# A change to a kernel

A Trainium2 kernel in raw Bass. Each change is traced through the code before it is run; then its result is given, and at the end why.

## The inputs

From the reference program:

~~~python
D_MODEL = 1024
BATCH = 1
SEQ = 512
DEPTH = 1
CTX_LEN = 256
GRID_W = 64
NORM_EPS = 1e-6
RW_HEAD = 64
RW_HEADS = D_MODEL // RW_HEAD
RW_DIM = RW_HEADS * RW_HEAD
RW_DECAY_LORA = 64
RW_AAA_LORA = 64
RW_GATE_LORA = 128
RW_GN_EPS = 64e-5
RW_COLS = 3 * RW_DIM + 2 * RW_DECAY_LORA + 2 * RW_AAA_LORA + RW_GATE_LORA
RW_SPLITS = (RW_DIM, 2 * RW_DIM, 3 * RW_DIM, 3 * RW_DIM + 2 * RW_DECAY_LORA, 3 * RW_DIM + 2 * RW_DECAY_LORA + 2 * RW_AAA_LORA)
SSM_DIM = 2 * D_MODEL
SSM_HEAD = 64
SSM_HEADS = SSM_DIM // SSM_HEAD
SSM_GROUPS = 4
SSM_HPG = SSM_HEADS // SSM_GROUPS
SSM_STATE = 128
SSM_CONV = 5
SSM_CHUNK = 128
SSM_BC = SSM_GROUPS * SSM_STATE
SSM_CONV_DIM = SSM_DIM + 2 * SSM_BC
SSM_COLS = SSM_DIM + SSM_CONV_DIM + 2 * SSM_HEADS
GATE_COLS = 2 * D_MODEL
N_IN = RW_COLS + SSM_COLS + GATE_COLS
IN_SPLITS = (RW_COLS, RW_COLS + SSM_COLS)
N_EXPERTS = 16
EXPERT_FF = 1024
EC_CAPACITY = 2
F32 = jnp.float32
DEPTH_2 = 2
N_MIXERS = 2
N_HGRN_LAYERS = DEPTH_2 // 2
def setup_inputs(seed=0):
    out = dict(first_inputs(seed))
    for name, value in second_inputs(seed + 1).items():
        if name != "x":
            out[name + "_2"] = value
    return out
def setup_inputs(seed=0):
    import zlib
    import numpy as np
    out = dict(_drawn_inputs(seed))
    spreads = {}
    factors = {'norm2_post': 8.0,
     'rw_w2': 3.039,
     'rw_a0': 3.124,
     'rw_ln_w': 6.165,
     'rw_ln_b': 5.531,
     'ssm_conv_b': 2.825,
     'ssm_d': 4.442,
     'ssm_norm': 4.393,
     'ctx_2': 3.279,
     'norm1_g_2': 4.995,
     'norm2_g_2': 2.816,
     'attn_q_gain_2': 8.0,
     'attn_k_gain_2': 8.0,
     'attn_sink_2': 8.0,
     'hgrn_o_gain_2': 8.0,
     'hgrn_lb_logits_2': 6.599,
     'ffn_conv_b_2': 8.0}
    for name, (base, spread) in spreads.items():
        noise = np.random.default_rng([zlib.crc32(name.encode()), seed]).standard_normal(out[name].shape)
        drawn = base * np.exp(spread * noise) if base else spread * noise
        out[name] = jnp.asarray(drawn.astype(out[name].dtype))
    for name, factor in factors.items():
        out[name] = (out[name] * factor).astype(out[name].dtype)
    return out
~~~

## The kernel

This version passes the check below. Parts that the changes do not touch are left out, as marked.

~~~python
from contextlib import ExitStack
import numpy as np
import concourse.bass as bass
from concourse import mybir
F32 = mybir.dt.float32
F32R = mybir.dt.float32r
ALU = mybir.AluOpType
ACT = mybir.ActivationFunctionType
AX = mybir.AxisListType.X
P = 128
BANK = 512
class Stage(ExitStack):
# ... lines 13 to 29 left out
CH = 128
# ... lines 31 to 34 left out
def rwkv(nc, pt, loras, params, edges, consts, ya):
# ... lines 36 to 40 left out
    with Stage(nc) as ctx:
        def sb(n, shape, dt=F32):
            return ctx.enter_context(nc.sbuf_tensor(f"rw_{n}", shape, dt))
# ... lines 44 to 52 left out
        ident, blockones, centre = sb("ident", [P, CH]), sb("blockones", [P, CH]), sb("centre", [P, CH])
# ... lines 54 to 67 left out
        st, sf = sb("st", [P, 5, 2, CH]), sb("sf", [P, 2, CH])
# ... lines 69 to 71 left out
        big = ctx.enter_context(nc.psum_tensor("rw_big", [P, 8, BANK], F32))
# ... lines 73 to 101 left out
        const_in, edge_in, raw_in, par_in = sem("const_in"), sem("edge_in"), sem("raw_in"), sem("par_in")
        cleared, edge_shifted, edge_done, shifted, centre_done, bonus_done = (sem(n) for n in ("cleared", "edge_shifted", "edge_done", "shifted", "centre_done", "bonus_done"))
        sq_done, piece_ready, piece_done = (sem(n) for n in ("sq_done", "piece_ready", "piece_done"))
        rstd_done, run_ready, decays_done, ops_ready = (sem(n) for n in ("rstd_done", "run_ready", "decays_done", "ops_ready"))
        g_ready, g_masked, tr_ready, tr_copied, eye_done = (sem(n) for n in ("g_ready", "g_masked", "tr_ready", "tr_copied", "eye_done"))
        t_ready, t_copied, xx_ready, x_updated = (sem(n) for n in ("t_ready", "t_copied", "xx_ready", "x_updated"))
        pv_ready, pv_copied, wu_ready, wu_copied, post_ready, post_done = (sem(n) for n in ("pv_ready", "pv_copied", "wu_ready", "wu_copied", "post_ready", "post_done"))
        hop_ready, hop_done, y_ready, ys_done, cent_ready, yq_done = (sem(n) for n in ("hop_ready", "hop_done", "y_ready", "ys_done", "cent_ready", "yq_done"))
        var_ready, yr_done, cent_used, bg_ready, out_done, stored = (sem(n) for n in ("var_ready", "yr_done", "cent_used", "bg_ready", "out_done", "stored"))
# ... lines 111 to 118 left out
        with nc.Block() as block:
# ... lines 120 to 494 left out
            def _(pe):
# ... lines 496 to 524 left out
                def outputs(i):
                    pe.wait_ge(hop_done, 4 * i + 4)
                    for c in range(4):
                        for d in range(2):
                            n = ORDER[d].index(c)
                            last = pe.matmul(big[:, Y, c * CH:(c + 1) * CH], st[:, n - 1, d], ar[:, d, c, 1], start=False, stop=c == 3 and d == 1)
                    last.then_inc(y_ready, 1)
# ... lines 532 to 557 left out
                def products(i, c):
                    for d in range(2):
                        if c:
                            pe.wait_ge(g_masked, 24 * i + 4 * c - 2 + 2 * d)
                        width = 2 * CH if c < 4 else CH
# ... lines 563 to 720 left out
def ssm(nc, pt, dt_bias, a_log, d_skip, params, consts, u_out):
    with Stage(nc) as ctx:
        def sb(n, shape, dt=F32):
            return ctx.enter_context(nc.sbuf_tensor(f"ss_{n}", shape, dt))
# ... lines 725 to 727 left out
        ident, tri, ones, one = sb("ident", [P, CH]), sb("tri", [P, 2, CH]), sb("ones", [P, CH]), sb("one", [P, 1])
# ... lines 729 to 743 left out
        big = ctx.enter_context(nc.psum_tensor("ss_big", [P, 8, 512], F32))
# ... lines 745 to 752 left out
        S = {n: sem(n) for n in names}
        def heads(ap):
            return ap.rearrange("p (h n) -> p h n", n=64)
        def kind(k, c, d, g):
            return kinds[:, k, c, d, GH * g:GH * g + GH].unsqueeze(2).to_broadcast([P, GH, 64])
# ... lines 758 to 762 left out
        def tiles(g, pair):
# ... lines 764 to 770 left out
        with nc.Block() as block:
            @block.sync
            def _(sp):
# ... lines 774 to 783 left out
                for dst, src in ((bias[:], dt_bias), (alog[:], a_log), (ident[:], consts["ident"]), (tri[:], consts["tri"]), (ones[:], consts["ones"]),
                                 (skip[:], d_skip), (par[:].rearrange("p (g t) n -> p g t n", g=NG), params.rearrange("g p t n -> p g t n"))):
                    sp.dma_start(dst, src).then_inc(S["const_in"], 16)
# ... lines 787 to 790 left out
                for g in range(NG):
# ... lines 792 to 794 left out
                    sp.dma_start(u_out[g * 4:g * 4 + 4].rearrange("a p t -> p a t"), ez[:]).then_inc(S["stored"], 16)
                    if g + 1 < NG:
                        load_z(g + 1)
                sp.wait_ge(S["stored"], 16 * NG)
            @block.vector
            def _(dve):
# ... lines 801 to 808 left out
                def silu(g, pair):
                    dve.wait_ge(S["sig_done"], 3 * g + pair + 1)
                    dve.tensor_tensor(tiles(g, pair), tiles(g, pair), ex_tiles(pair), ALU.mult).then_inc(S["silu_done"], 1)
# ... lines 812 to 814 left out
                dve.wait_ge(S["const_in"], 112)
# ... lines 816 to 846 left out
                for g in range(NG):
                    more = g + 1 < NG
                    for s, (n, d) in enumerate(steps):
# ... lines 850 to 860 left out
                        if n >= 2:
# ... lines 862 to 865 left out
                            dve.tensor_tensor(heads(tmp[:, m % 2]), heads(big[:, INTER, :]), kind(ECUM, c, d, g), ALU.mult).then_inc(S["tmp_done"], 1)
# ... lines 867 to 891 left out
            def _(act):
# ... lines 893 to 901 left out
                def gate(g, pair):
# ... lines 903 to 905 left out
                    act.activation(ex_tiles(pair), tiles(g, pair), ACT.Sigmoid).then_inc(S["sig_done"], 1)
# ... lines 907 to 917 left out
                def y_copy(g, k):
                    c = (2, 1, 3, 0)[k]
                    act.wait_ge(S["tmp_used"], 8 * g + 4 + k + 1)
                    act.copy(ys[:, c], big[:, c, :]).then_inc(S["ys_copied"], 1)
# ... lines 922 to 944 left out
                for g in range(NG):
# ... lines 946 to 974 left out
                    if g:
                        act.wait_ge(S["stored"], 16 * g)
# ... lines 977 to 983 left out
            def _(pool):
                pool.wait_ge(S["kinds_done"], 2)
                for g in range(NG):
                    tok = lambda c: heads(xtok[:, g % 2, 512 * c:512 * c + 512])
                    pool.wait_ge(S["tr_copied"], TURNS * g + 6)
                    for s, (n, d) in enumerate(steps):
                        c = ORDER[d][n]
                        if n < 5:
# ... lines 992 to 994 left out
                            pool.tensor_tensor(heads(xw[:, i % 2]), tok(c), kind(WJ, c, d, g), ALU.mult).then_inc(S["xw_done"], 1)
                        if s < 4:
                            if 4 * g + s >= 2:
                                pool.wait_ge(S["skip_done"], 4 * g + s - 1)
                            pool.tensor_tensor(heads(xs[:, s % 2]), tok(s), skip[:, GH * g:GH * g + GH].unsqueeze(2).to_broadcast([P, GH, 64]), ALU.mult).then_inc(S["xs_done"], 1)
                        if s == 3:
                            pool.wait_ge(S["tr_copied"], TURNS * g + 7)
                        if n >= 2:
# ... lines 1003 to 1005 left out
                            pool.tensor_tensor(heads(xdt[:, m % 2]), tok(c), kind(DT, c, d, g), ALU.mult).then_inc(S["xdt_done"], 1)
                            for half in range(2):
                                b = 2 * m + half
                                pool.wait_ge(S["exp_done"], b + 1)
                                pool.tensor_tensor(seg[:, b % 4], seg[:, b % 4], cbt[:, g % 2, c].unsqueeze(1).to_broadcast([P, 4, CH]), ALU.mult).then_inc(S["g_done"], 1)
            @block.tensor
            def _(pe):
# ... lines 1013 to 1043 left out
                pe.wait_ge(S["const_in"], 112)
# ... lines 1045 to 1059 left out
                for g in range(NG):
                    more = g + 1 < NG
                    pe.wait_ge(S["tr_copied"], TURNS * g + TURNS)
                    for s, (n, d) in enumerate(steps):
# ... lines 1064 to 1070 left out
                        if s in (2, 3):
                            if g and s == 2:
                                pe.wait_ge(S["out_done"], g)
                            for t in (2 * s - 4, 2 * s - 3):
                                pe.wait_ge(S["xs_done"], 4 * g + t + 1)
                                pe.matmul(big[:, t, :], ident[:], xs[:, t % 2], start=True, stop=False).then_inc(S["skip_done"], 1)
# ... lines 1077 to 1079 left out
                        if n >= 2:
# ... lines 1081 to 1101 left out
                            pe.matmul(big[:, c, :], ident[:], tmp[:, m % 2], start=False, stop=j >= 4).then_inc(S["tmp_used"], 1)
# ... lines 1103 to 1132 left out
N_EXP, CAP = 16, 64
def kept_at(nc):
    return -(-nc.sbuf_base // 32) * 32
def moe(nc, ht, router, w1, w3, w2, consts, out):
    KH = KD // 2
    PAIRS = N_EXP // 2
    with Stage(nc) as ctx:
        def sb(n, shape, dt=F32):
            return ctx.enter_context(nc.sbuf_tensor(f"ex_{n}", shape, dt))
# ... lines 1142 to 1150 left out
        wr, ident = sb("wr", [P, KD, N_EXP]), sb("ident", [P, P])
        pick, slots, slot_of = sb("pick", [N_EXP, PAIRS, P]), sb("slots", [P, CAP]), sb("slot_of", [P, 1])
# ... lines 1153 to 1163 left out
        big = ctx.enter_context(nc.psum_tensor("ex_big", [P, 8, 512], F32))
        S = {n: ctx.sem(f"ro_{n}") for n in (
            "loaded logits maxed exped aff_done rows_ready slots_done cols_ready hot_done ht_ready ht_copied ht_split xe_ready xe_copied sel_ready sel_done").split()}
# ... lines 1167 to 1171 left out
        stored = sem("stored")
# ... lines 1173 to 1179 left out
        with nc.Block() as block:
            @block.sync
            def _(sp):
                sp.dma_start(ident[:], consts["ident"]).then_inc(S["loaded"], 16)
# ... lines 1184 to 1200 left out
            def _(pe):
# ... lines 1202 to 1290 left out
                pe.wait_ge(back_done, KD * (PAIRS - 1))
                pe.wait_ge(S["sel_done"], PAIRS)
# ... lines 1293 to 1295 left out
            def _(act):
                for n in range(8):
                    act.wait_ge(S["ht_ready"], n + 1)
                    act.copy(htok_hi[:, n // 2, (n % 2) * 512:(n % 2) * 512 + 512], big[:, 2 + n % 6, :]).then_inc(S["ht_copied"], 1)
                act.wait_ge(S["maxed"], 1)
                act.activation(aff[:], aff[:], ACT.Exp).then_inc(S["exped"], 1)
                def gathered(n):
                    half, k = n // KD, n % KD
                    act.wait_ge(S["xe_ready"], n + 1)
                    act.copy(xe[:, k, half * 512:half * 512 + 512], big[:, gather_bank(n), :]).then_inc(S["xe_copied"], 1)
                for n in range(KD):
                    gathered(n)
                for e in range(N_EXP):
# ... lines 1309 to 1319 left out
                    for half in range(2):
                        act.copy(ye[64 * par:64 * par + 64, pair % 2, half * 512:half * 512 + 512], big[64 * half:64 * half + 64, 6 + par, :]).then_inc(ye_done, 1)
            @block.vector
            def _(dve):
# ... lines 1324 to 1333 left out
                dve.drain().then_inc(S["maxed"], 1)
                dve.wait_ge(S["exped"], 1)
                dve.tensor_reduce(mx[:], aff[:], AX, ALU.add)
                dve.drain()
                dve.reciprocal(mx[:], mx[:])
                dve.drain()
                dve.tensor_tensor(aff[:], aff[:], mx[:].unsqueeze(2).to_broadcast([P, 4, N_EXP]), ALU.mult)
# ... lines 1341 to 1359 left out
                for half in range(2):
                    for t in range(4):
                        dve.tensor_tensor(onehot[:, half, t].rearrange("p (e c) -> p e c", c=CAP), slot_t[:, t, 8 * half:8 * half + 8].unsqueeze(2).to_broadcast([P, 8, CAP]),
                                                 slots[:].unsqueeze(1).to_broadcast([P, 8, CAP]), ALU.is_equal).then_inc(S["hot_done"], 1)
# ... lines 1364 to 1397 left out
                add_back(N_EXP, PAIRS - 1, range(KD))
            @block.gpsimd
            def _(pool):
                for d in range(0, KD, 2):
                    pool.wait_ge(back_done, KD * (PAIRS - 1) + d + 2)
                    pool.dma_start(out[d * P:(d + 2) * P, :].rearrange("(k p) t -> p k t", p=P), res[:, d:d + 2]).then_inc(stored, 16)
                pool.wait_ge(stored, 16 * KD // 2)
HQ, HD = 16, 64
ATT_SCALE = HD ** -0.5
def attention(nc, qkv, sinks, gains, consts, o_out):
    GROUPS, BLOCKS = 4, 6
    PLAN = [("pair", n) for n in range(3)] + [("sums_q", 0), ("sums_k", 0)] + [("pair", n) for n in range(3, 7)] + [("turn", 0)] + [("pair", n) for n in range(7, 12)]
    slots = [("sums_q", 0, 0), ("sums_k", 0, 0), ("turn", 0, 0)]
    for grp in range(GROUPS):
        for kind, n in PLAN:
            if kind == "pair":
                slots.append((kind, grp, n))
            elif grp + 1 < GROUPS:
                slots.append((kind, grp + 1, 0))
    PAIRS = 12
    N_PAIRS = GROUPS * PAIRS
    with Stage(nc) as ctx:
        def sb(n, shape, dt=F32):
            return ctx.enter_context(nc.sbuf_tensor(f"at_{n}", shape, dt))
        ident, blockones, turn = sb("ident", [P, CH]), sb("blockones", [P, CH]), sb("turn", [P, CH])
        cos, sin, mask = sb("cos", [P, LAT]), sb("sin", [P, LAT]), sb("mask", [P, 3 * CH])
        ident_r, mask_r = sb("ident_r", [P, CH], F32R), sb("mask_r", [P, 3 * CH], F32R)
        sink, nsink, gain, eps = sb("sink", [P, HQ]), sb("nsink", [P, HQ]), sb("gain", [P, 2]), sb("eps", [P, 1])
        x = sb("x", [P, 2, 3, TOK])
        v = sb("v", [HD, 2, TOK])
        sq, rstd = sb("sq", [P, 3, TOK]), sb("rstd", [P, 3, TOK])
# ... lines 1429 to 1441 stand in the diff
            return n // BLOCKS, n % BLOCKS
        def index(s):
            return slots[s][1] * PAIRS + slots[s][2]
        def kind(s):
            return slots[s][0] if 0 <= s < len(slots) else None
        def window(b):
            lo, hi = max(0, b - 1), min(3, b + 1)
            return (lo, hi) if b < 4 else (0, -1)
        def local(b):
            lo, hi = window(b)
            return (hi - lo + 1) * CH
        def width(b):
            return local(b) + 256
        def keys(b):
            lo, hi = window(b)
            return list(range(lo, hi + 1)) + [4, 5]
        def turns(b):
            tiles = 2 * len(keys(b))
            return [range(k, min(k + 4, tiles)) for k in range(0, tiles, 4)]
# ... lines 1461 to 1469 left out
        def scores_of(s):
            w = width(pair_of(s)[1])
            return region(s, 0, 2 * max(w, 512)).rearrange("p (h w) -> p h w", h=2)[:, :, 0:w]
        def probs(s):
            w = width(pair_of(s)[1])
            return p[:, index(s) % 3, 0:2 * w].rearrange("p (h w) -> p h w", h=2)
        def stat(s, a, b):
            return st[:, index(s) % 4, a:b]
        STEPS = range(-2, len(slots) + 1)
        with nc.Block() as block:
            @block.sync
            def _(sp):
                def load(g):
                    if g >= 2:
                        sp.wait_ge(S["scores"], PAIRS * (g - 1))
# ... lines 1485 to 1489 left out
                for dst, src in ((blockones[:], consts["blockones"]), (ident[:], consts["ident"]), (gain[:], gains), (turn[:], consts["turn"])):
                    sp.dma_start(dst, src).then_inc(S["first_in"], 16)
                for dst, src in ((cos[:], consts["cos"]), (sin[:], consts["sin"]), (mask[:], consts["window"]), (sink[:], sinks)):
                    sp.dma_start(dst, src).then_inc(S["const_in"], 16)
                load(1)
                for g in range(GROUPS):
                    if g + 2 < GROUPS:
                        load(g + 2)
                    sp.wait_ge(S["o_copied"], PAIRS * (g + 1))
                    sp.dma_start(o_out[g * 256:(g + 1) * 256, :].rearrange("(a p) t -> p a t", p=P), o[:, g % 2]).then_inc(S[f"stored{g % 2}"], 16)
                for half in range(2):
                    sp.wait_ge(S[f"stored{half}"], 8 * GROUPS)
            @block.vector
            def _(dve):
                def consts_prepared():
                    dve.wait_ge(S["first_in"], 64)
                    dve.wait_ge(S["const_in"], 64)
                    dve.tensor_copy(ident_r[:], ident[:])
                    dve.tensor_copy(mask_r[:], mask[:])
                    dve.tensor_scalar(nsink[:], sink[:], -1.0, None, ALU.mult)
                    dve.drain().then_inc(S["consts_done"], 1)
                def normalize(g):
                    dve.wait_ge(S["rstd_done"], g + 1)
                    for k in range(3):
                        dve.scalar_tensor_tensor(x[:, g % 2, k], x[:, g % 2, k], gain[:, k // 2:k // 2 + 1], rstd[:, k], ALU.mult, ALU.mult)
                    dve.drain().then_inc(S["normed"], 1)
                def rope(s):
                    g = slots[s][1]
                    dve.wait_ge(S["turn_ready"], g + 1)
                    turned = region(s, 0, 1536).rearrange("p (k n) -> p k n", k=3)
                    dve.tensor_tensor(sq[:, :, 0:LAT], turned, sin[:].unsqueeze(1).to_broadcast([P, 3, LAT]), ALU.mult)
                    dve.drain()
                    dve.wait_ge(S["cos_done"], g + 1)
                    dve.tensor_tensor(x[:, g % 2, :, 0:LAT], rstd[:, :, 0:LAT], sq[:, :, 0:LAT], ALU.add)
                    dve.drain().then_inc(S["roped"], 1)
                def maxima(s):
                    h0 = 4 * slots[s][1] + 2 * pair_of(s)[0]
                    dve.wait_ge(S["scores"], index(s) + 1)
                    dve.tensor_reduce(stat(s, 0, 2), scores_of(s), AX, ALU.max)
                    dve.drain()
                    dve.scalar_tensor_tensor(stat(s, 2, 4), stat(s, 0, 2), -ATT_SCALE, nsink[:, h0:h0 + 2], ALU.mult, ALU.min)
                    dve.drain()
                    dve.tensor_tensor(stat(s, 4, 6), stat(s, 2, 4), sink[:, h0:h0 + 2], ALU.add)
                    dve.drain().then_inc(S["maxed"], 1)
                def denominators(s):
# ... lines 1535 to 1542 stand in the diff
                    n = index(s)
                    tiles = turns(pair_of(s)[1])[k]
                    dve.wait_ge(S["pt_ready"], turned_until[n] + k + 1)
# ... lines 1546 to 1563 stand in the diff
                        normalize(slots[s][1])
            @block.scalar
            def _(act):
                def square(g):
                    act.wait_ge(S[f"head_in{g % 2}"], 64 * (g // 2 + 1))
                    if g:
                        act.wait_ge(S["roped"], g)
                    act.activation(sq[:], x[:, g % 2], ACT.Square)
                    act.drain().then_inc(S["squares"], 1)
                def logs(s):
                    k, g, _ = slots[s]
                    if k == "sums_q":
                        act.wait_ge(S["sums_ready"], 2 * g + 1)
                        act.activation(rstd[:, 0:2], region(s, 0, 1536).rearrange("p (k n) -> p k n", k=2), ACT.Ln, scale=1.0 / HD, bias=eps[:]).then_inc(S["rstd_logs"], 1)
                        return
                    act.wait_ge(S["sums_ready"], 2 * g + 2)
                    act.activation(rstd[:, 2], region(s, 0, TOK), ACT.Ln, scale=1.0 / HD, bias=eps[:])
                    act.copy(vt[:, g % 2].rearrange("p c n -> p (c n)"), region(s, 1024, 1408)).then_inc(S["vt_copied"], 1)
                    act.drain()
                    act.activation(rstd[:], rstd[:], ACT.Exp, scale=-0.5)
                    act.drain().then_inc(S["rstd_done"], 1)
                def exponentials(s):
                    n = index(s)
                    act.wait_ge(S["maxed"], n + 1)
                    if n >= 3:
                        act.wait_ge(S["pt_ready"], turned_until[n - 2])
                    for h in range(2):
                        act.activation(probs(s)[:, h], scores_of(s)[:, h], ACT.Exp, scale=ATT_SCALE, bias=stat(s, 2 + h, 3 + h), accum_out=stat(s, 8 + h, 9 + h))
                    act.activation(stat(s, 6, 8), stat(s, 4, 6), ACT.Exp)
                    act.drain().then_inc(S["exped"], 1)
                def copy_turned(s):
                    n = index(s)
# ... lines 1596 to 1609 stand in the diff
                    if kind(s) == "pair" and len(turns(pair_of(s)[1])) > 1:
                        copy_turned(s)
                    if kind(s + 2) == "pair":
                        exponentials(s + 2)
                        if slots[s + 2][2] == 1 and slots[s + 2][1] + 1 < GROUPS:
                            square(slots[s + 2][1] + 1)
# ... lines 1616 to 1636 stand in the diff
                        cosines(slots[s][1])
            @block.tensor
            def _(pe):
                def set_free(s):
                    if s < 0:
                        return
                    k, g, _ = slots[s]
                    if k == "pair":
                        pe.wait_ge(S["exped"], index(s) + 1)
                    elif k == "sums_q":
                        pe.wait_ge(S["rstd_logs"], g + 1)
                    elif k == "sums_k":
                        pe.wait_ge(S["vt_copied"], g + 1)
                    else:
                        pe.wait_ge(S["roped"], g + 1)
                def sums(s):
                    k, g, _ = slots[s]
                    if k == "sums_q":
                        pe.wait_ge(S["squares"], g + 1)
                        for n, a, b, at in ((0, 0, 512, 0), (0, 512, TOK, 512), (1, 0, 256, TOK), (1, 256, TOK, 1024)):
                            last = pe.matmul(region(s, at, at + b - a), blockones[:], sq[:, n, a:b], start=True, stop=True)
                    else:
                        for a, b in ((0, 512), (512, TOK)):
                            pe.matmul(region(s, a, b), blockones[:], sq[:, 2, a:b], start=True, stop=True)
                        for c in range(6):
                            last = pe.transpose(region(s, 1024 + c * HD, 1024 + (c + 1) * HD), v[:, g % 2, c * CH:(c + 1) * CH], ident[0:HD, 0:HD])
                    last.then_inc(S["sums_ready"], 1)
                def quarter_turn(s):
                    g = slots[s][1]
                    pe.wait_ge(S["normed"], g + 1)
                    for k in range(3):
                        last = pe.matmul(region(s, 512 * k, 512 * k + 512), turn[:], x[:, g % 2, k, 0:LAT], start=True, stop=True)
                    last.then_inc(S["turn_ready"], 1)
                def scores(s):
                    g = slots[s][1]
                    a, b = pair_of(s)
                    w, lw, lo = width(b), local(b), window(b)[0]
                    pe.wait_ge(S["roped"], g + 1)
                    pe.wait_ge(S["consts_done"], 1)
# ... lines 1676 to 1680 left out
                    if w > 512:
                        product(0, lw + CH, w, LAT + CH, True).then_inc(S["shared_done"], 1)
                    if lw:
# ... lines 1684 to 1687 left out
                        if w > 512:
                            pe.wait_ge(S["shared_done"], sum(1 for n in range(index(s) + 1) if width(n % BLOCKS) > 512))
                        product(1, 0, lw, lo * CH, False)
                    if w > 512:
                        product(0, lw, lw + CH, LAT, True)
                        last = product(1, lw, w, LAT, True)
                    else:
                        product(0, lw, w, LAT, True)
                        last = product(1, lw, w, LAT, True)
                    last.then_inc(S["scores"], 1)
                def produce(s):
                    k = kind(s)
                    if k is None:
                        return
                    set_free(s - 2)
                    if k == "pair":
                        scores(s)
                    elif k == "turn":
                        quarter_turn(s)
                    else:
                        sums(s)
                def turned(s, k):
# ... lines 1710 to 1716 stand in the diff
                        if by_act:
                            pe.wait_ge(S["pt_copied_act"], by_act)
                    for q, tile in enumerate(tiles):
                        last = pe.transpose(big[:, T_BANK, q * CH:(q + 1) * CH], p[:, n % 3, tile * CH:(tile + 1) * CH], ident[:])
                    last.then_inc(S["pt_ready"], 1)
                def values(s, first):
                    n = index(s)
                    g, b = n // PAIRS, pair_of(s)[1]
                    tiles = keys(b)
                    cut = (len(tiles) + 1) // 2
                    if first:
                        by_dve, by_act = copies_until(n + 1, 0)
                        pe.wait_ge(S["pt_copied"], by_dve)
# ... lines 1730 to 1736 stand in the diff
                                             start=(k == 0), stop=(k == len(tiles) - 1))
                    if not first:
                        last.then_inc(S["pv_ready"], 1)
                pe.wait_ge(S["first_in"], 64)
                for s in STEPS:
                    groups = len(turns(pair_of(s)[1])) if kind(s) == "pair" else 0
                    if groups:
                        turned(s, 0)
                    produce(s + 2)
                    if groups > 1:
                        turned(s, 1)
                    if kind(s - 1) == "pair":
                        values(s - 1, True)
                    if groups > 2:
                        turned(s, 2)
                    if kind(s - 1) == "pair":
                        values(s - 1, False)
# ... lines 1754 to 1757 left out
class WeightUnits:
    def __init__(self, ctx, name, units, slots, size):
        nc = ctx.nc
        self.units, self.slots = units, slots
        self.w_hi = [ctx.enter_context(nc.sbuf_tensor(f"{name}_w_hi{s}", [P, size], F32R)) for s in range(slots)]
        self.w_raw, self.w_lo = zip(*(raw_and_low(ctx, f"{name}_w{s}", [P, size]) for s in range(slots)))
        self.loaded = [ctx.sem(f"{name}_w_loaded{s}") for s in range(slots)]
        self.hi_done, self.ready, self.used = (ctx.sem(f"{name}_{n}") for n in ("w_hi_done", "w_ready", "w_used"))
    def view(self, tiles, u):
        k, n = self.units[u].shape[1:]
        return tiles[u % self.slots][:, 0:k * n].rearrange("p (k n) -> p k n", k=k)
    def load(self, sp, u):
        if u < len(self.units):
            if u >= self.slots:
                sp.wait_ge(self.used, u - self.slots + 1)
            sp.dma_start(self.view(self.w_raw, u), self.units[u]).then_inc(self.loaded[u % self.slots], 16)
    def hi_part(self, act, u):
        if u < len(self.units):
            act.wait_ge(self.loaded[u % self.slots], 16 * (u // self.slots) + 16)
            act.copy(self.view(self.w_hi, u), self.view(self.w_raw, u)).then_inc(self.hi_done, 1)
# ... lines 1778 to 1781 left out
    def products(self, pe, u, acc, x_hi, x_lo, spans, k0=0, first=True, last=True, x_ready=None):
        pe.wait_ge(self.ready, u + 1)
        w_hi, w_lo = self.view(self.w_hi, u), self.view(self.w_lo, u)
        tiles = w_hi.shape[1]
        for k in range(tiles):
            if x_ready is not None:
                pe.wait_ge(x_ready, k0 + k + 1)
            for part, xs in ((w_hi, x_hi), (w_hi, x_lo), (w_lo, x_hi)):
                for a, b in spans:
                    op = pe.matmul(acc[:, a:b], part[:, k], xs[:, k0 + k, a:b], start=(first and k == 0 and part is w_hi and xs is x_hi),
                                   stop=(last and k == tiles - 1 and part is w_lo))
        op.then_inc(self.used, 1)
        return op
def ffn_chain(nc, name, tokens, o_in, w_o, x_in, up, conv, down, x_out, gate_mod, first, second, tail=()):
# ... lines 1796 to 1810 left out
    with Stage(nc) as ctx:
        def sb(n, shape, dt=F32):
            return ctx.enter_context(nc.sbuf_tensor(f"{name}_{n}", shape, dt))
# ... lines 1814 to 1837 left out
        rstd_done = [sem("o_rstd"), sem("d_rstd")]
        scaled = [sem("h_scaled"), sem("t_scaled")]
# ... lines 1840 to 1850 left out
        with nc.Block() as block:
# ... lines 1852 to 1908 left out
            def _(act):
# ... lines 1910 to 1916 left out
                def norm(p, f):
# ... lines 1918 to 1920 left out
                    act.activation(rstd[:], rstd[:], ACT.Exp, scale=-0.5).then_inc(rstd_done[p], 1)
                    for k in range(KD):
                        act.wait_ge(scaled[p], k + 1)
# ... lines 1924 to 1927 left out
                        act.copy(x_hi[:, k], sq[k % 3]).then_inc(shifted[p], 1)
                w.hi_part(act, 0)
                for c in range(4):
                    act.wait_ge(in_loaded[c], 16)
                    k = slice(2 * c, 2 * c + 2)
                    act.copy(x_hi[:, k], o_raw[:, k]).then_inc(in_hi, 1)
# ... lines 1934 to 1954 left out
                for k in range(FT):
                    act.wait_ge(value_done, k + 1)
                    act.copy(a_buf[:, k], ff[:, k]).then_inc(ff_hi, 1)
# ... lines 1958 to 1964 left out
                for j, (dst, g, toks) in enumerate(outs):
                    w.hi_part(act, H0 + j + 2)
                    if j % 2 == 0:
# ... lines 1968 to 1970 left out
                        act.copy(ff[:, j % 8, 0:toks], acc[(D0 + KD + j) % 3][:, 0:toks]).then_inc(t_out[0], 1)
            @block.vector
            def _(dve):
# ... lines 1974 to 1983 left out
                def norm(p):
                    dve.wait_ge(rstd_done[p], 1)
                    for k in range(KD):
                        if k >= 3:
                            dve.drain()
                        dve.tensor_tensor(sq[k % 3], x[:, k], rstd[:], ALU.mult).then_inc(scaled[p], 1)
# ... lines 1990 to 2008 left out
                    dve.scalar_tensor_tensor(fac[:, 1, s], mod[:, 0, first["scale"]:first["scale"] + KD, s], 1.0, gains[:, 0], ALU.add, ALU.mult)
                    dve.tensor_copy(fac[:, 2, s], mod[:, 0, GATE2:GATE2 + KD, s])
                    if to_tail:
                        dve.scalar_tensor_tensor(fac[:, 3, s], mod[:, 1, second["scale"]:second["scale"] + KD, s], 1.0, gains[:, 1], ALU.add, ALU.mult)
# ... lines 2013 to 2071 left out
class RowNorm:
    def __init__(self, ctx, name, count, sq, rstd, sums, ones, eps, on_pe=False):
        self.count, self.sq, self.rstd, self.sums, self.ones, self.eps, self.on_pe = count, sq, rstd, sums, ones, eps, on_pe
        self.taken = ctx.sem(f"{name}_sq_taken")
# ... lines 2076 to 2080 left out
    def square(self, act, k, src):
        if k == self.count - 1:
            act.preload_act_table_set("natural_log")
        if k >= 3:
            act.wait_ge(self.taken if self.on_pe else self.added, k - 2)
# ... lines 2086 to 2091 left out
    def total(self, pe, spans):
        if self.on_pe:
            for k in range(self.count):
# ... lines 2095 to 2097 left out
                last.then_inc(self.taken if k < self.count - 1 else self.summed, 1)
# ... lines 2099 to 2106 left out
    def root(self, act, n):
# ... lines 2108 to 2110 left out
        act.activation(self.rstd, self.rstd, ACT.Exp, scale=-0.5).then_inc(self.rooted, 1)
def merge_chain(nc, name, ya, w_a, yb, b_gain, w_b, gates, w_out, x_in, x_out, h, mods, post, gain, ones_in):
# ... lines 2113 to 2119 left out
    with Stage(nc) as ctx:
        def sb(n, shape, dt=F32):
            return ctx.enter_context(nc.sbuf_tensor(f"{name}_{n}", shape, dt))
# ... lines 2123 to 2147 left out
        consts_done, a_hi_done, a_ready, ga_done, gb_done = (sem(n) for n in ("consts_done", "a_hi_done", "a_ready", "ga_done", "gb_done"))
        a_taken, b_taken, b_scaled, b_hi_done, b_ready = (sem(n) for n in ("a_taken", "b_taken", "b_scaled", "b_hi_done", "b_ready"))
        m_hi_done, m_ready, o_taken, x_done, h_scaled, x_stored = (sem(n) for n in (
            "m_hi_done", "m_ready", "o_taken", "x_done", "h_scaled", "x_stored"))
        ml = b_raw[:, KD:KB]
        with nc.Block() as block:
# ... lines 2154 to 2175 left out
            def _(pe):
# ... lines 2177 to 2190 left out
                for c in range(KD):
                    if c >= 3:
                        pe.wait_ge(o_taken, c - 2)
# ... lines 2194 to 2197 left out
            def _(act):
                def b_part(k):
                    act.wait_ge(b_scaled, k + 1)
                    act.activation(b_hi[:, k], b_raw[:, k], ACT.Identity, scale=b_gains[:, k:k + 1]).then_inc(b_hi_done, 1)
                w.hi_part(act, 0)
                for c in range(4):
                    act.wait_ge(a_in[c], 16)
                    k = slice(2 * c, 2 * c + 2)
                    act.copy(a_hi[:, k], a_raw[:, k]).then_inc(a_hi_done, 1)
# ... lines 2207 to 2210 left out
                act.wait_ge(consts_done, 1)
# ... lines 2212 to 2223 left out
                for c in range(KD):
# ... lines 2225 to 2228 left out
                    if c:
                        act.wait_ge(b_taken, c)
                        act.copy(m_hi[:, c - 1], m_raw[:, c - 1]).then_inc(m_hi_done, 1)
                act.wait_ge(b_taken, KD)
                act.copy(m_hi[:, KD - 1], m_raw[:, KD - 1]).then_inc(m_hi_done, 1)
                for c in range(KD):
                    w.hi_part(act, W0 + c + 2)
                    act.wait_ge(o_taken, c + 1)
# ... lines 2237 to 2246 left out
            def _(dve):
# ... lines 2248 to 2267 left out
                dve.drain().then_inc(consts_done, 1)
# ... lines 2269 to 2298 left out
                for c in range(KD):
                    w.lo_part(dve, W0 + c + 2)
                    dve.wait_ge(w.used, W0 + c + 1)
                    dve.tensor_copy(ml[:, c], acc[(KB + c) % 3][:]).then_inc(o_taken, 1)
# ... lines 2303 to 2322 left out
class ModulationRows:
# ... lines 2324 to 2326 left out
        sb = lambda n, shape: ctx.enter_context(nc.sbuf_tensor(f"{name}_{n}", shape, F32))
# ... lines 2328 to 2334 left out
    def load_vectors(self, sp):
        sp.dma_start(self.vec[:], self.cond_rows.unsqueeze(0).to_broadcast([P, 3, D])).then_inc(self.vec_in, 16)
# ... lines 2337 to 2356 left out
def norm_chain(nc, name, tokens, x_in, x_out, mods, kinds, gain, shift, scale, ones_in, tail, post=None, rows=None):
# ... lines 2358 to 2363 left out
    with Stage(nc) as ctx:
        def sb(n, shape, dt=F32):
            return ctx.enter_context(nc.sbuf_tensor(f"{name}_{n}", shape, dt))
# ... lines 2367 to 2382 left out
        loaded, consts_done, x_done, scaled, shifted, h_ready, out_free = (sem(n) for n in (
# ... lines 2384 to 2408 left out
        with nc.Block() as block:
# ... lines 2410 to 2455 left out
            def evict(eng, copy, j):
# ... lines 2457 to 2460 left out
                copy(stage[:, j % 8, 0:toks], acc[j % 3][:, 0:toks]).then_inc(t_out[evictor(j)], 1)
# ... lines 2462 to 2564 left out
def hgrn(nc, hp, lb_logits, gain, consts, out):
    LEVELS = 7
    ORDER = ((4, 5, 0, 1, 2, 3), (5, 4, 3, 2, 1, 0))
    with Stage(nc) as ctx:
        def sb(n, shape, dt=F32):
            return ctx.enter_context(nc.sbuf_tensor(f"hg_{n}", shape, dt))
        def sem(n):
            return ctx.sem(f"hg_{n}")
        ident, ones = sb("ident", [P, CH]), sb("ones", [P, CH])
# ... lines 2574 to 2588 left out
        big = ctx.enter_context(nc.psum_tensor("hg_big", [P, 8, BANK], F32))
# ... lines 2590 to 2592 left out
        logits_in, ident_in, span_in, const_in = (sem(n) for n in ("logits_in", "ident_in", "span_in", "const_in"))
# ... lines 2594 to 2599 left out
        o_ready, o_copied, sum_ready, rstd_done, out_done, stored = (sem(n) for n in ("o_ready", "o_copied", "sum_ready", "rstd_done", "out_done", "stored"))
        FILLS, PAIRS = 12, 8
# ... lines 2602 to 2619 left out
        with nc.Block() as block:
# ... lines 2621 to 2657 left out
            def _(act):
# ... lines 2659 to 2693 left out
                def squares(i):
# ... lines 2695 to 2835 left out
            def _(pe):
# ... lines 2837 to 2921 left out
                def outputs(i):
                    pe.wait_ge(st_done, 5 * i + 5)
                    pe.wait_ge(sel_done, PAIRS * i + PAIRS)
                    for c in range(4):
                        dst = big[:, Y, c * CH:(c + 1) * CH]
                        for d in range(2):
                            pe.matmul(dst, state[:, d, ORDER[d].index(c)], qd[:, d, c], start=d == 0, stop=False)
                        last = pe.matmul(dst, vt[:, c], a[:, c], start=False, stop=True)
                    last.then_inc(o_ready, 1)
# ... lines 2931 to 2962 left out
def modulation(nc, name, w, cond, consts, out, groups):
    QUARTERS, COLS = 4, 4
    SLOTS = 2
    with Stage(nc) as ctx:
        sb = lambda n, shape: ctx.enter_context(nc.sbuf_tensor(f"{name}_{n}", shape, F32))
        sem = lambda n: ctx.sem(f"{name}_{n}")
        w_slot = [sb(f"w{s}", [P, KD, BANK]) for s in range(SLOTS)]
        x, ident, fold = sb("x", [P, KD, 2]), sb("ident", [P, P]), sb("fold", [P, 2])
# ... lines 2971 to 2976 left out
        x_loaded, x_ready, acc_ready, sums_ready, turned_ready, res_done, stored = (sem(n) for n in (
# ... lines 2978 to 3040 left out
def shape_constants():
# ... lines 3042 to 3068 left out
    inv=(np.float32(10000.0)**(-np.arange(16,dtype=f)/np.float32(16))).astype(f)
# ... lines 3070 to 3092 left out
def program(nc, a, out):
# ... lines 3094 to 3097 left out
    def tiles(t, tokens, cols=4):
# ... lines 3099 to 3138 left out
    def tiled(w, width=512):
# ... lines 3140 to 3206 left out
~~~

## The check

Each version is built for the chip and then run in the instruction-level simulator with its race detector on. The run must end, and the outputs must be finite and agree with the reference within bounds. A version can fail by a data race, a semaphore race, a deadlock, NaN or inf, wrong values, a read of memory that it has not written, or a refusal by the build. The simulator fills memory that was never written with NaN and refuses most reads of bytes that still belong to an earlier tile. The race detector takes semaphore waits and drains, with what follows from them, as order. Queue order serves between TensorE's matmuls and transposes, except in the row-tile case below; on another engine it does not order a compute instruction's write after an earlier compute instruction's read, whatever the distance. It also counts as data races, when nothing orders them, two engines on one PSUM bank and 32-partition quadrant, reads included; two matmuls from different row tiles of one tiling mode into one bank and quadrant; and two Pool instructions in which different Q7 cores both read or both write the same 16 partitions, the cores being counted from each operand's start partition. A wait on an engine's compute instruction covers its earlier compute instructions. Most reads of SBUF or PSUM bytes last written under another tensor's name are refused, padding included.

## Change 1, to the kernel above

~~~diff
--- before.py
+++ after.py
@@ -1429,13 +1429,15 @@
         vt = sb("vt", [P, 2, 6, HD])
         p = sb("p", [P, 3, 1280])
         pt_s = sb("pt", [P, 2, 1280])
-        st = sb("st", [P, 4, 12])
+        st = sb("st", [P, 4, 10])
+        inv = sb("inv", [P, 3, 2, HD])
+        inv_t = sb("inv_t", [P, 2, CH])
         o = sb("o", [P, 2, 2, TOK])
         big = ctx.enter_context(nc.psum_tensor("at_big", [P, 8, 512], F32))
         flat = big[:].rearrange("p b n -> p (b n)")
         T_BANK, O_BANK = 6, 7
         S = {n: ctx.sem(f"at_{n}") for n in (
-            "first_in const_in eps_done head_in0 head_in1 consts_done squares sums_ready rstd_logs rstd_done vt_copied normed turn_ready cos_done roped shared_done scores maxed exped den_done scaled "
+            "first_in const_in eps_done head_in0 head_in1 consts_done squares sums_ready rstd_logs rstd_done vt_copied normed turn_ready cos_done roped shared_done scores maxed exped den_done inv_ready inv_copied "
             "pt_ready pt_copied pt_copied_act pv_ready o_copied stored0 stored1").split()}
         def pair_of(s):
             _, grp, n = slots[s]
@@ -1535,8 +1537,18 @@
                     dve.wait_ge(S["exped"], index(s) + 1)
                     dve.tensor_tensor(stat(s, 0, 2), stat(s, 8, 10), stat(s, 6, 8), ALU.add)
                     dve.drain()
-                    dve.reciprocal(stat(s, 10, 12), stat(s, 0, 2))
-                    dve.drain().then_inc(S["den_done"], 1)
+                    if index(s) >= 3:
+                        dve.wait_ge(S["inv_ready"], index(s) - 2)
+                    dve.reciprocal(inv[:, index(s) % 3], stat(s, 0, 2).unsqueeze(2).to_broadcast([P, 2, HD])).then_inc(S["den_done"], 1)
+                def outputs(s):
+                    n = index(s)
+                    a, b = pair_of(s)
+                    g = n // PAIRS
+                    dve.wait_ge(S["inv_copied"], n + 1)
+                    dve.wait_ge(S["pv_ready"], n + 1)
+                    if g >= 2 and n % PAIRS == 0:
+                        dve.wait_ge(S[f"stored{g % 2}"], 16 * (g // 2))
+                    dve.tensor_tensor(o[:, g % 2, a, b * CH:(b + 1) * CH], big[:, O_BANK, 0:CH], inv_t[:, n % 2], ALU.mult).then_inc(S["o_copied"], 1)
                 def copy_turned(s, k):
                     if k == 1:
                         return
@@ -1546,18 +1558,20 @@
                     dve.tensor_copy(pt_s[:, n % 2, tiles[0] * CH:(tiles[-1] + 1) * CH], big[:, T_BANK, 0:len(tiles) * CH]).then_inc(S["pt_copied"], 1)
                 dve.memset(eps[:], 1e-6).then_inc(S["eps_done"], 1)
                 consts_prepared()
-                for s in STEPS:
+                for s in range(-2, len(slots) + 2):
                     groups = len(turns(pair_of(s)[1])) if kind(s) == "pair" else 0
                     if groups:
                         copy_turned(s, 0)
-                    if kind(s + 1) == "pair":
-                        denominators(s + 1)
+                    if kind(s - 2) == "pair":
+                        outputs(s - 2)
                     if kind(s + 2) == "pair":
                         maxima(s + 2)
                     elif kind(s + 2) == "turn":
                         rope(s + 2)
                     for k in range(1, groups):
                         copy_turned(s, k)
+                    if kind(s) == "pair":
+                        denominators(s)
                     if kind(s + 2) == "sums_k" and slots[s + 2][1] == 0:
                         normalize(0)
                     if kind(s) == "sums_k" and slots[s][1]:
@@ -1596,14 +1610,12 @@
                     tiles = turns(pair_of(s)[1])[1]
                     act.wait_ge(S["pt_ready"], turned_until[n] + 2)
                     act.copy(pt_s[:, n % 2, tiles[0] * CH:(tiles[-1] + 1) * CH], big[:, T_BANK, 0:len(tiles) * CH]).then_inc(S["pt_copied_act"], 1)
-                def outputs(s):
+                def inverses(s):
                     n = index(s)
-                    a, b = pair_of(s)
-                    g = n // PAIRS
-                    act.wait_ge(S["pv_ready"], n + 1)
-                    if g >= 2 and n % PAIRS == 0:
-                        act.wait_ge(S[f"stored{g % 2}"], 16 * (g // 2))
-                    act.copy(o[:, g % 2, a, b * CH:(b + 1) * CH], big[:, O_BANK, 0:CH]).then_inc(S["o_copied"], 1)
+                    act.wait_ge(S["inv_ready"], n + 1)
+                    if n >= 2:
+                        act.wait_ge(S["o_copied"], n - 1)
+                    act.copy(inv_t[:, n % 2], big[:, O_BANK, CH:2 * CH]).then_inc(S["inv_copied"], 1)
                 act.wait_ge(S["eps_done"], 1)
                 square(0)
                 for s in STEPS:
@@ -1616,21 +1628,14 @@
                     elif kind(s + 2) in ("sums_q", "sums_k"):
                         logs(s + 2)
                     if kind(s - 1) == "pair":
-                        outputs(s - 1)
+                        inverses(s - 1)
             @block.gpsimd
             def _(pool):
                 def cosines(g):
                     pool.wait_ge(S["normed"], g + 1)
                     pool.wait_ge(S["consts_done"], 1)
                     pool.tensor_tensor(rstd[:, :, 0:LAT], x[:, g % 2, :, 0:LAT], cos[:].unsqueeze(1).to_broadcast([P, 3, LAT]), ALU.mult).then_inc(S["cos_done"], 1)
-                def scale(s):
-                    w = width(pair_of(s)[1])
-                    pool.wait_ge(S["den_done"], index(s) + 1)
-                    for h in range(2):
-                        pool.tensor_tensor(probs(s)[:, h], probs(s)[:, h], stat(s, 10 + h, 11 + h).to_broadcast([P, w]), ALU.mult).then_inc(S["scaled"], 1)
                 for s in STEPS:
-                    if kind(s + 1) == "pair":
-                        scale(s + 1)
                     if kind(s + 2) == "sums_k" and slots[s + 2][1] == 0:
                         cosines(0)
                     if kind(s) == "sums_k" and slots[s][1]:
@@ -1710,7 +1715,7 @@
                     n = index(s)
                     b = pair_of(s)[1]
                     tiles = turns(b)[k]
-                    pe.wait_ge(S["scaled"], 2 * n + 1 + tiles[-1] // len(keys(b)))
+                    pe.wait_ge(S["exped"], n + 1)
                     if turned_until[n] + k:
                         by_dve, by_act = copies_until(n, k)
                         pe.wait_ge(S["pt_copied"], by_dve)
@@ -1730,7 +1735,10 @@
                         pe.wait_ge(S["pt_copied_act"], by_act)
                         pe.wait_ge(S["vt_copied"], g + 1)
                         if n:
+                            pe.wait_ge(S["inv_copied"], n)
                             pe.wait_ge(S["o_copied"], n)
+                        pe.wait_ge(S["den_done"], n + 1)
+                        pe.transpose(big[:, O_BANK, CH:2 * CH], inv[:, n % 3].rearrange("p h d -> p (h d)"), ident[:]).then_inc(S["inv_ready"], 1)
                     for k in range(*((0, cut) if first else (cut, len(tiles)))):
                         for h in range(2):
                             last = pe.matmul(big[64 * h:64 * h + 64, O_BANK, 0:CH], vt[:, g % 2, tiles[k]], pt_s[:, n % 2, (h * len(tiles) + k) * CH:(h * len(tiles) + k + 1) * CH],
~~~

### Trace

1. The diff, hunk by hunk.
- Allocations: `st` shrinks to 10 columns. New are `inv` [P, 3, 2, 64] and `inv_t` [P, 2, 128]. `scaled` is replaced by `inv_ready` and `inv_copied`.
- DVE `denominators`: the reciprocal now goes, broadcast over HD, into `inv[:, n % 3]` and increments `den_done` itself. A new DVE `outputs` multiplies `big[:, O_BANK, 0:CH]` by `inv_t[:, n % 2]` into `o`.
- DVE loop: one step longer, with `outputs(s - 2)` early and `denominators(s)` late.
- ACT: `outputs` is replaced by `inverses`, which copies `big[:, O_BANK, CH:2 * CH]` to `inv_t`.
- ACT loop calls `inverses(s - 1)`; Pool `scale` is removed.
- PE `turned` waits on `exped` instead of `scaled`.
- PE `values(s, True)` waits on `inv_copied` and `den_done`, then transposes `inv` into bank 7, columns 128:256.

2. Arithmetic. `inv` flattened is [query, (h d)]; its transpose is [(h d), query], the layout of the product in `big[64 * h:64 * h + 64, O_BANK, 0:CH]`. Each output column is scaled by the inverse denominator of its query and head, which equals scaling the probabilities first. The highest `stat` column still used is `stat(s, 8, 10)`, inside 10. The transpose with `first_mm` behaviour precedes the `start=(k == 0)` matmuls, so it clears no open group. The matmuls clear bits only, and columns 128:256 keep their data. DVE `outputs` has one PSUM input, which is legal. Growth is about 2.5 KiB per partition.

3. Bank 7, the new users. For pair n, PE issues the transpose, which increments `inv_ready` to n + 1. Directly after it, with no wait between, come `pe.matmul(big[64 * h:64 * h + 64, O_BANK, 0:CH], ...)` for k in `0..cut`. The rest follow in `values(s, False)`, whose last matmul increments `pv_ready`. ACT `inverses` has two waits: `act.wait_ge(S["inv_ready"], n + 1)` and, for n >= 2, `act.wait_ge(S["o_copied"], n - 1)`. It then reads `big[:, O_BANK, CH:2 * CH]` on all 128 partitions.

4. Is that ACT read ordered against the matmuls of the same pair? Take n = 0, slot s = 3.
- PE runs `values(3, True)` in step s = 4: waits `den_done >= 1`, transposes, then 2 tiles × 2 heads of matmuls (b = 0, keys [0, 1, 4, 5], cut 2).
- ACT runs `inverses(3)` in its step s = 4, after `copy_turned(4)` and `exponentials(6)`.
- `copy_turned(4)` waits `pt_ready >= turned_until[1] + 2`, raised by PE `turned(4, 1)`, which precedes `values(3, True)`. It orders nothing of pair 0's matmuls.
- `exponentials(6)` has n = 3 and waits `pt_ready >= turned_until[1]`, the transposes of pair 0, earlier still. It also waits `maxed >= 4`.
- `maxima(6)` runs in DVE step 4 and waits `scores >= 4`, raised in `produce(6)`, ahead of `values(3, True)` in PE step 4. DVE step 4 calls `outputs(2)` only if slot 2 is a pair, and it is "turn". So no `pv_ready` wait lies behind `maxed >= 4`.
- ACT therefore knows PE only up to the transpose; the matmuls come later.

5. The other direction: does PE wait for the copy before the matmuls? The only `inv_copied` wait on PE is `pe.wait_ge(S["inv_copied"], n)` under `if n`, which covers pair n − 1. For n = 0 there is none. Between `values(3, True)` and `values(3, False)` stands `turned(4, 2)` (pair 1 has 10 tiles, 3 turns). It waits on `pt_copied_act`, raised by `copy_turned(4)`, which precedes `inverses(3)` on ACT. The first-half matmuls have already been issued by then. So the ACT read of columns 128:256 and the TensorE writes of columns 0:128 are in one bank, on quadrants 0–1 (h = 0) and 2–3 (h = 1), with no semaphore either way. The Trainium skill, page "PSUM — Partial Sum Buffer", states that two engines on one bank and quadrant collide even at disjoint columns, and the check counts this as a data race. A middle pair, n = 20, waits only on `inv_ready >= 21` and `o_copied >= 19`; the last, n = 47, on 48 and 46. The fault recurs for every pair.

6. DVE against ACT and PE on bank 7. `outputs` waits `inv_copied >= n + 1` and `pv_ready >= n + 1`, so its read follows both. The next transpose waits `inv_copied >= n` and `o_copied >= n`, which puts it behind both readers of pair n − 1.

7. `inv` and `inv_t` reuse. Slot n % 3 is rewritten at n + 3 after `inv_ready >= index(s) - 2`: for index 3 this is 1, the transpose of pair 0. `inv_t[:, 0]` is rewritten at n = 2 after `o_copied >= 1`, the DVE read of pair 0. First reads follow writes under the same names through `den_done` and `inv_copied`.

8. Removed drain and removed `scale`. The old `dve.drain()` after the reciprocal is gone. The reciprocal of pair n reads `stat(s, 0, 2)` in slot n % 4 in step s. `maxima` rewrites that slot for index n + 4, in step s + 2 at the earliest. In step s + 1, `maxima`, `rope` or `denominators(s + 1)` usually carries a drain. In step s + 2, `outputs(s)` waits `inv_copied >= n + 1`, which follows `den_done >= n + 1` through PE and ACT, before `maxima`. ACT's rewrite of columns 6:10 follows `maxed` for n + 4, hence the same chain. `p` slot n % 3 is read by PE after `exped >= n + 1` and rewritten after `pt_ready >= turned_until[n - 2]`, with Pool no longer a party.

9. Deadlock? PE step 4 needs `den_done >= 1`, from DVE step 3, whose waits are `pt_ready` of pair 0, `scores >= 3` and `exped >= 1`, all raised by PE step 3 or earlier. PE step 5 needs `o_copied >= 1` from DVE step 5 `outputs(3)`. Ahead of it `copy_turned(5, 0)` needs PE `turned(5, 0)`, issued before `values(4, True)`. `inv_copied >= 1` comes from ACT step 4, which needs `maxed >= 4` from DVE step 4, raised before `outputs(3)`. At the end, the last slot L = len(slots) − 1 is a pair; `outputs(L)` runs at s = L + 2 = len(slots) + 1, inside `range(-2, len(slots) + 2)`, so `o_copied` reaches 48 for the final store. No cycle appears in these trips.

10. Forecast. Values, counts and buffer reuse hold up. The ACT copy out of bank 7 has no order against the value matmuls into bank 7 on any schedule, and it is met at pair 0 of attention. The run is expected to stop there with a PSUM bank conflict reported as a data race.

Verdict before the run: it fails with a data race (chance of passing: 5 in 100).

### Result

The version failed with a data race.

~~~text
PsumBankConflict: PSUM bank conflict (core 0): Activation READ(at_big) and the earlier PE WRITE(at_big) both use PSUM bank 7, partitions 0-31, and nothing orders them: the earlier instruction is PE instruction #16079 and engine Activation is only synchronized with PE instructions through #16076.
Prior Instruction I-28569 :  PE Matmult out=[dt.float32@at_big_set+3584:[[4096, 64], [1, 128]]] in=[dt.float32@at_pt_set+128:[[2560, 128], [1, 128]], dt.float32@at_vt_set+64:[[768, 128], [1, 64]]] start_tensor_calc=False stop_tensor_calc=False tile_size=(128, 64) tile_position=(0, 0) 
Current Instruction I-27964 : ACT TensorCopy wait:S[at_inv_ready]>=1 out=[dt.float32@at_inv_t_set:[[256, 128], [1, 128]]] in=[dt.float32@at_big_set+3712:[[4096, 128], [1, 128]]]  update:S[at_inv_copied]++1
~~~

## Trying a fix

Steps 4 and 5 found this: ACT's copy, behind `at_inv_ready` >= 1, knows PE only through #16076, while matmul #16079 writes bank 7, partitions 0-31. ACT has to wait for `pv_ready`; a PE wait before the matmuls would also serve, but would hold PE.

~~~diff
--- before.py
+++ after.py
@@ -1613,5 +1613,5 @@
                 def inverses(s):
                     n = index(s)
-                    act.wait_ge(S["inv_ready"], n + 1)
+                    act.wait_ge(S["pv_ready"], n + 1)
                     if n >= 2:
                         act.wait_ge(S["o_copied"], n - 1)
~~~

The last value matmul raises `pv_ready`, so the wait covers both the transpose and every matmul of the pair; the next transpose already waits for `inv_copied` and `o_copied`. The replaced ACT `outputs` waited for the same count at the same place, so no cycle is expected. The copy now reads after `start` has cleared written-bits, but columns 128:256 keep their data. A hidden fault elsewhere remains the main risk. Chance of passing: 88 in 100.

The patched version passed the check.

The run confirms that the wait on `pv_ready` closes the conflict and that the rest of the change passes with it in the simulator; the patched version was not run on a chip. The patch cures the fault. A PE wait for `inv_copied >= n + 1` after the transpose is the other place, untried.

## Why change 1 failed

The rule comes from the Trainium skill, page "PSUM — Partial Sum Buffer": two engines may not use one bank and quadrant at once, even at disjoint columns. Before the change, ACT read this bank only after `pv_ready >= n + 1`. By that page a chip is harmed whenever the two accesses overlap: `PSUM_COLLISION`, status 1004, mostly wrong reads (not run).

The trace in hindsight. The forecast was right. Steps 3 and 5 decided it, with the conclusion of step 4. Steps 4 and 9 misread slot 6. After pairs 0 to 2 in slots 3 to 5, `PLAN` puts `("sums_q", 1, 0)` in slot 6, and pair 3 is slot 8. So `exponentials(6)`, `maxima(6)` and the wait `maxed >= 4` do not occur in loop step s = 4. ACT runs `logs(6)` there, which waits `sums_ready >= 3`, raised in `produce(6)` ahead of `values(3, True)`, so the conclusion of step 4 stands. Step 9 also counts `exped >= 1` among the counts that PE raises; ACT raises it, in `exponentials(3)` of its loop step s = 1, so no cycle follows. Steps 4, 5, 8 and 9 rested on `turned_until` and `copies_until`, whose definitions are left out; the message bears out step 4's conclusion. The first run stopped at the conflict, so it did not test steps 2 and 6 to 9 to the end. The patched version keeps the `inv` transpose, the undrained reciprocal, DVE's multiply out of PSUM and the longer DVE loop, and it passed, which supports steps 2 and 6 to 9 in the simulator only, apart from the misread slot and the engine named for `exped`.

To carry over. When a change places a second result in free columns of a PSUM bank that matmuls also write, check that its ScalarE or VectorE reader is ordered against every access that another engine makes to that bank and quadrant, not only behind the instruction that produced its own columns.
